# A change to a kernel

A Trainium2 kernel in raw Bass. Each change is traced through the code before it is run; then its result is given, and at the end why.

## The inputs

From the reference program:

~~~python
D_MODEL = 1024
BATCH = 1
SEQ = 256
DEPTH = 2
GRID_W = 64
N_MIXERS = 2
NA_HEADS = 16
NA_HEAD_DIM = D_MODEL // NA_HEADS
NA_KH = 8
NA_KW = 16
DA_HEADS = 8
DA_HEAD_DIM = D_MODEL // (2 * DA_HEADS)
Q_BLOCK = 128
T5_BUCKETS = 32
T5_MAX_DIST = 128
D_FF = 2816
CONV_WIDTH = 3
PLE_DIM = 256
N_NORMS = 5
N_A_LAYERS = (DEPTH + 1) // 2
N_B_LAYERS = DEPTH // 2
EPS = 1e-6
DEPTH_2 = 1
HG_HEADS = 4
HG_KDIM = 128
HG_VDIM = 128
HG_FDIM = HG_HEADS * HG_KDIM
HG_WIDTH = HG_HEADS * HG_VDIM
CHUNK = 64
MLA_HEADS = 4
Q_LORA = 256
KV_LORA = 128
NOPE_DIM = 128
ROPE_DIM = 64
V_DIM = 128
QK_DIM = NOPE_DIM + ROPE_DIM
MLA_WIDTH = MLA_HEADS * V_DIM
QBLOCK = 128
ROPE_THETA = 10000.0
MIX_WIDTH = HG_WIDTH + MLA_WIDTH
IN_SIZES = (HG_FDIM, HG_FDIM, HG_WIDTH, HG_WIDTH, Q_LORA, KV_LORA, ROPE_DIM)
IN_WIDTH = sum(IN_SIZES)
_drawn_inputs = setup_inputs
def setup_inputs(seed=0):
    out = dict(first_inputs(seed))
    for name, value in second_inputs(seed + 1).items():
        if name != "x":
            out[name + "_2"] = value
    return out
def setup_inputs(seed=0):
    import zlib
    import numpy as np
    out = dict(_drawn_inputs(seed))
    spreads = {}
    factors = {'ffn_conv_b': 3.507,
     'ln_ffn1_2': 8.0,
     'ln_mix_2': 6.291,
     'hg_out_norm_2': 26.36,
     'q_a_norm_2': 8.0,
     'kv_a_norm_2': 24.4,
     'ln_ffn2_2': 27.742,
     'ln_ple_2': 64.0,
     'ln_final_2': 8.238,
     'p_2': 3.441,
     'w_ple_gate_2': 5.162,
     'w_ple_proj_2': 3.444}
    for name, (base, spread) in spreads.items():
        noise = np.random.default_rng([zlib.crc32(name.encode()), seed]).standard_normal(out[name].shape)
        drawn = base * np.exp(spread * noise) if base else spread * noise
        out[name] = __import__('jax').numpy.asarray(drawn.astype(out[name].dtype))
    for name, factor in factors.items():
        out[name] = (out[name] * factor).astype(out[name].dtype)
    return out
~~~

## The kernel

This version passes the check below. Parts that the changes do not touch are left out, as marked.

~~~python
from contextlib import ExitStack
import math
import numpy as np
import concourse.bass as bass
from concourse import mybir
ALU = mybir.AluOpType
ACT = mybir.ActivationFunctionType
F32 = mybir.dt.float32
F32R = mybir.dt.float32r
I32 = mybir.dt.int32
AX = mybir.AxisListType
P = 128
S = 256
T = S // P
D = 1024
KT = D // P
BANK = 512
# ... lines 18 to 27 left out
WORK = 4
# ... lines 29 to 41 left out
PHASES = ["na", "ffn", "ple", "da", "ffn", "ple", "glu", "mix", "glu", "ple"]
# ... lines 43 to 55 left out
def plan(w):
    slabs = []
    G = {}
    H = {}
    B = {}
    count = {"g": 0, "h": 0, "used": 0, "down": 0, "acc": 0, "x": 0}
    evacuations, FREE = [0] * WORK, []
    ev = []
    E = {}
    cols = [0, 0]
    X = {}
    ACC = {}
    def stage(name, groups, steps=()):
        G[name] = count["g"]
        for i in range(groups):
            if i in steps:
                FREE.append(("split", count["h"] + max(n for n, at in enumerate(steps) if at == i) + 1))
            else:
                evacuations[count["g"] % WORK] += 1
                FREE.append(("read", evacuations[count["g"] % WORK]))
            count["g"] += 1
        count["h"] += len(steps)
        H[name] = count["h"]
# ... lines 79 to 83 left out
    def t_slab(mat, c0, g):
        add(mat[:, c0:c0 + 256].rearrange("(k p) n -> p k n", p=P), KT, 256, ("bank", g))
    def n_slab(mat, kh, c0, n, key):
        add(mat[kh * 512:(kh + 1) * 512, c0:c0 + n].rearrange("(k p) n -> p k n", p=P), 4, n, key)
    def acc_slabs(mat, ph):
        a = ACC[ph] = count["acc"]
        count["acc"] += 5 if PHASES[ph] == "ple" else 4
        if PHASES[ph] in ("na", "da", "mix"):
            for i, key in enumerate(("used", "used", ("acc", a + 3), ("acc", a + 4))):
                n_slab(mat, 1 - i // 2 if PHASES[ph] == "mix" else i // 2, (i % 2) * 512, 512, key)
        else:
            for i, key in enumerate(("used", ("acc", a + 3), "used", ("acc", a + 5))):
                n_slab(mat, i % 2, (i // 2) * 512, 512, key)
    def norm_stage(ph, t):
        if PHASES[ph] != "ple" and ph not in UNSCALED:
# ... lines 99 to 104 stand in the diff
        cols[1] += squares
        ev.append((n, scale, cols[1], parts))
    def normalized(name):
        count["x"] += 1
        X[name] = count["x"]
    for t in range(T):
        event(f"pre0.{t}", 1, None, 2, 2)
    for ph, kind in enumerate(PHASES):
        layer = ph // 3 if ph < 6 else 0
        if kind == "ple":
            stage(f"pp{ph}", 3)
        norm_stage(ph, 0)
        if ph == 0:
            stage("vec", 1)
        B[ph] = len(slabs)
        if kind in ("na", "da"):
# ... lines 121 to 124 left out
            for name in BANK_ORDER[ph].split():
                if name == "n1":
                    norm_stage(ph, 1)
                elif name == "taps":
                    stage("taps", 1)
                elif name[0] == "o":
# ... lines 131 to 135 left out
                    stage(f"o{ph}.{name[1]}", 2, (0, 1) * 2)
                elif name[0] in "cTV":
                    stage(f"{name[0]}{ph}.{name[1:]}", 1,
                          (0,) if name[0] == "V" and kind == "na" else ())
                else:
                    stage(f"v{ph}.{name[1:]}", 1)
            for i in range(12):
                if i in COLUMN_SLABS[ph]:
                    n = COLUMN_SLABS[ph].index(i)
# ... lines 145 to 151 left out
        elif kind in ("ffn", "glu"):
            norm_stage(ph, 1)
            stage(f"up{ph}", 2 * EARLY_UP)
            if PHASES[ph + 1] == "ple":
                stage(f"pT{ph + 1}", 1, (0,))
            stage(f"late_up{ph}", 2 * (FT - EARLY_UP))
# ... lines 158 to 164 left out
            B[f"tiles{ph}"] = (0, FT, 2 * FT, 3 * FT)[(1, 4, 6, 8).index(ph)]
# ... lines 166 to 173 left out
        elif kind == "ple":
            pr = w["ple_w_proj"][layer] if ph < 6 else w["w_ple_proj_2"][0]
            ga = w["ple_w_gate"][layer] if ph < 6 else w["w_ple_gate_2"][0]
            stage(f"last_pp{ph}", 1)
# ... lines 178 to 180 left out
        else:
# ... lines 182 to 187 left out
            stage("c0", 1)
# ... lines 189 to 191 left out
            stage("hf0", 1)
            stage("c1", 1)
            stage("hf1", 1)
# ... lines 195 to 197 left out
            stage("m", 2, (0, 1) * 3)
            stage("hq0", 1)
            t_slab(win, 0, G["hq0"])
            stage("q", 4)
            add(w["w_q_up_2"][0].rearrange("(k p) n -> p k n", p=P), 2, MLA_HEADS * QK, ("bank", G["q"] + 3))
            stage("kn", 2)
            stage("vm", 2)
            add(w["w_kv_up_2"][0].rearrange("(k p) n -> p k n", p=P), 1, MLA_HEADS * (NOPE + VD),
                ("bank", G["vm"] + 1))
            stage("hq1", 1)
            t_slab(win, 256, G["hq1"])
            stage("qt", 4)
            stage("cum", 2)
            stage("kt", 2)
            stage("hi", 2)
# ... lines 213 to 216 left out
            for u in range(MLA_HEADS):
                stage(f"T7.{u}", 1)
                if u == MLA_HEADS - 1:
                    stage("lev0", 2)
                stage(f"V7.{u}", 1)
            stage("omla", 2, (0, 1))
            for i in range(1, QUAD + 1):
                stage(f"lev{i}", 2)
            stage("cross", 1)
            stage("ho", 2)
            stage("om", 2, (0, 1))
# ... lines 228 to 233 left out
        for name in order:
            n = 3 if kind == "ple" and name == "pre1" else 2
            event(f"{name[:-1]}{ph if name[:4] == 'post' else ph + 1}.{name[-1]}", 1,
                  1.0 / D if kind == "ffn" and name[:4] == "post" else None, n, n)
    return slabs, G, H, B, ev, E, X, ACC, FREE, cols[0]
def two_blocks(nc, w, out):
    slabs, G, H, B, EV, E, X, ACC, FREE, n_cols = plan(w)
    n_slabs = len(slabs)
    ctx = ExitStack()
    with ctx:
        def sb(name, shape, dt=F32):
            return ctx.enter_context(nc.sbuf_tensor(name, shape, dt))
        def sem(name):
            return ctx.enter_context(nc.semaphore(name))
        acc = ctx.enter_context(nc.psum_tensor("acc", [P, 4, BANK], F32))
        work = ctx.enter_context(nc.psum_tensor("work", [P, WORK, BANK], F32))
# ... lines 250 to 254 left out
        pts7 = sb("pts7", [P, 2, BANK])
        hT_both = sb("hT_both", [P, KT, 2, S], F32R)
        hT_hi, hT_lo = hT_both[:, :, 0, :], hT_both[:, :, 1, :]
# ... lines 258 to 263 left out
        ident = sb("ident", [P, P])
# ... lines 265 to 290 left out
        qT, kT, vtok = z(0, 2048, (KT, S)), z(2048, 4096, (KT, S)), z(4096, 6144, (T, D))
# ... lines 292 to 295 left out
        sc, pts = z(9432, 11480, (4, BANK)), z(11480, 12504, (2, BANK))
# ... lines 297 to 306 left out
        sc7 = z(9728, 11776, (4, BANK))
# ... lines 308 to 317 left out
        junk = z(10240, 12288, (4, BANK))
# ... lines 319 to 327 left out
        bank_full = [sem(f"bank_full{i}") for i in range(WORK)]
# ... lines 329 to 341 left out
        xn_ready, x_ready = sem("xn_ready"), sem("x_ready")
        part_hi, part_ready = sem("part_hi"), sem("part_ready")
# ... lines 344 to 353 left out
        turn_full, x_quarter = sem("turn_full"), sem("x_quarter")
# ... lines 355 to 359 left out
        sems = {"used": used, "down": down_done, "acc": acc_full, "gate": gate_full}
        def full(eng, g):
            eng.wait_ge(bank_full[g % WORK], g // WORK + 1)
        def evacuated(eng, g):
            kind, n = FREE[g]
            if kind == "split":
                eng.wait_ge(part_ready, n)
            else:
                eng.wait_ge(bank_free[g % WORK], n)
        def open_bank(pe, g):
            if g >= WORK:
                evacuated(pe, g - WORK)
            return work[:, g % WORK, :]
        def released(eng, n):
            key, value = slabs[n][3]
            if key == "bank":
                full(eng, value)
            else:
                eng.wait_ge(sems[key], value)
# ... lines 379 to 382 left out
        def ple_next(ph):
            return PHASES[ph + 1] == "ple"
# ... lines 385 to 390 left out
        seen = (slice(0, S), slice(S, S + P))
# ... lines 392 to 395 left out
        def over(ap, n):
            return bass.AP(ap.tensor, ap.offset, [*ap.ap, [0, n]])
        def backwards(ap):
            step, n = ap.ap[-1]
            return bass.AP(ap.tensor, ap.offset + step * (n - 1), [*ap.ap[:-1], [-step, n]])
        NEAR = [(0, 0, 96, 63, 32), (0, 96, 32, 39, 16), (1, 0, 32, 31, 16), (1, 32, 96, 23, 0)]
        def grid_order(ap):
            return bass.AP(ap.tensor, ap.offset + S - 1, [ap.ap[0], [-1, 4], [-4, 64]])
        def window2(ap):
            return bass.AP(ap.tensor, ap.offset, [ap.ap[0], [P, 2], [1, S]])
        def bank(g, a=None):
            v = work[:, g % WORK, :]
            return v if a is None else v.rearrange("p (a b) -> p a b", a=a)
        ACC_TURN = [(ph, t) for ph, kind in enumerate(PHASES) if kind != "ple" for t in range(T)]
        BLOCKS = [0, 4, 1, 5, 2, 6, 3, 7]
        def split_order(ph):
# ... lines 412 to 419 stand in the diff
            return vecT[:, GAIN[ph] + k:GAIN[ph] + k + 1]
        def output_half(ph, q, t, j):
            src = bank(G[f"o{ph}.{q}"] + t)[:, j * 256:j * 256 + 256].rearrange("p (a b) -> p a b", a=2)
            k = 2 * j if q == 0 else 4 + 2 * j
            return backwards(src), slice(k, k + 2), slice(t * P, (t + 1) * P)
        def gate_piece(n):
            if n < 3:
                return xn[:, n // 2, (n % 2) * 512:(n % 2) * 512 + 512], acc[:, n, :]
            return xn[:, 1, 256 * n - 256:256 * n], acc[:, 6 - n, 0:256]
        def ple_index(ph):
            return (2, 5, 9).index(ph)
        UNITS = 8
        units_before = {0: 0, 3: UNITS, 7: 2 * UNITS}
        rows = [(w["norm_g"][l, i], KT) for l in range(2) for i in (0, 2, 4)]
        rows += [(w[k][0], KT) for k in ("ln_ffn1_2", "ln_mix_2", "ln_ffn2_2", "ln_ple_2")]
        rows += [(w["q_a_norm_2"][0], 2), (w["kv_a_norm_2"][0], 1), (w["da_subln_g"][0], 1)]
        starts = [sum(n for _, n in rows[:i]) for i in range(len(rows))]
        def early_rows(eng):
            for (src, n), at in zip(rows[1:7], starts[1:7]):
                eng.dma_start(vrow[at:at + n, :], src.rearrange("(r p) -> r p", p=P)).then_inc(rows_loaded, 16)
        def late_rows(eng):
            for (src, n), at in zip(rows[7:], starts[7:]):
                eng.dma_start(wrow[at - N_EARLY:at - N_EARLY + n, :], src.rearrange("(r p) -> r p", p=P))\
                    .then_inc(late_rows_loaded, 16)
        def tap_rows(eng):
            for l in range(2):
                eng.dma_start(crow[0:3 * FT, l, :], w["ffn_conv_w"][l].rearrange("k (f p) -> (k f) p", p=P))\
                    .then_inc(taps_loaded, 16)
                eng.dma_start(crow[3 * FT:4 * FT, l, :], w["ffn_conv_b"][l].rearrange("(f p) -> f p", p=P))\
                    .then_inc(taps_loaded, 16)
        def load_rpb(eng, h0, loaded, part=None):
            for a, p0, n, last_col, first_key in NEAR if part is None else NEAR[part:part + 1]:
                for r in range(4):
                    at = near_rows[p0 + r:p0 + r + 1, :, a, :]
                    src = bass.AP(w["na_rpb"].tensor, (h0 * RPB_H + 4 + r) * RPB_W + 15 - last_col + first_key,
                                  [[1, n // 4], [RPB_H * RPB_W, 8], [1, 125]])
                    eng.dma_start(bass.AP(at.tensor, at.offset, [[4 * at.ap[0][0], n // 4], [250, 8], [1, 125]]), src)\
# ... lines 457 to 459 left out
        def _(sp):
# ... lines 461 to 464 left out
            for t in range(T):
                src = w["x"][0]
                sp.dma_start(x[:, t, :],
                             bass.AP(src.tensor, src.offset + 32 * t * D, [[D, 32], [64 * D, 4], [1, D]]))\
# ... lines 469 to 489 left out
            for i, (t, q) in enumerate(((0, 0), (0, 1), (1, 1))):
                half = slice(q * 512, (q + 1) * 512)
# ... lines 492 to 495 left out
        def _(pool):
# ... lines 497 to 501 left out
            def select(view, fill, steps, last):
                for i, (base, pattern, mult, op) in enumerate(steps):
                    ins = pool.affine_select(out=view, in_=view, compare_op=op, fill=fill, base=base,
                                             pattern=pattern, channel_multiplier=mult)
                    if last is not None and i == len(steps) - 1:
# ... lines 507 to 510 left out
            def powers(name):
                while raised[0] <= names.index(name):
# ... lines 513 to 531 left out
            link(pool.memset(ident[:, :], 0.0))
            select(ident[:, :], 1.0, [(0, [[-1, P]], 1, ALU.not_equal)], ident_ready)
# ... lines 534 to 566 left out
            pool.wait_ge(x_ready, 4)
# ... lines 568 to 576 left out
            for h in range(DA_HEADS):
                pool.dma_start(bias[:, h, :], bass.AP(eb_dram.tensor, h * 512, [[1, P], [1, 384]]))\
                    .then_inc(bias_dma, 16)
            for ph in range(1, 10):
# ... lines 581 to 584 left out
                if ph == 6:
                    pool.dma_start(lbr, bass.AP(w["hg_lb_logits_2"].tensor, 0, [[0, P], [HGW, 2], [1, HGW]]))\
# ... lines 587 to 634 left out
        def _(act):
# ... lines 636 to 645 left out
            def feed_half(i):
                n = fed[0]
                size = slabs[n][1] * slabs[n][2] // 2
                half = slice(i * size, (i + 1) * size)
                act.wait_ge(landed[n % RAW], landing(n))
                if n >= RING:
                    released(act, n - RING)
                ins = act.activation(w_hi[:, n % RING, half], raw[:, n % RAW, half], ACT.Copy)
                if i == 1:
                    ins.then_inc(hi_done, 1)
                    fed[0] += 1
            def square_sum(junk, v, col, scale=1.0):
                act.activation(junk, v, ACT.Square, scale=scale, accum_out=ssq[:, col:col + 1]).then_inc(sq_done, 1)
            def split(dst, src, scale=1.0):
                act.activation(dst, src, ACT.Copy, scale=scale).then_inc(part_hi, 1)
            def tile_parts(ph, t, steps=range(8)):
                if ph < 10:
                    for i in steps:
# ... lines 664 to 674 stand in the diff
                    if q == 1 and quarters:
                        act.wait_ge(x_quarter, ple_index(ph - 1) + 1)
                    elif ph:
                        act.wait_ge(x_ready, 4 * (ph - 1) + 2 * t + min(q, 1) + 1)
                    elif q == 0:
                        act.wait_ge(x_loaded[t], 16)
                    cs = slice(256 + q * 256, 512 + q * 256) if q and quarters else slice(q * 512, (q + 1) * 512)
                    square_sum((pp if ph == 10 else xn)[:, t, cs], x[:, t, cs], E[f"pre{ph}.{t}"][1] + q, 1.0 / 32)
            def post(ph, t, qs=range(2)):
                for q in qs:
                    if ph in ACC:
# ... lines 686 to 693 left out
                    square_sum(junk[:, 2 * t + q, :], acc[:, 2 * t + q, :], E[f"post{ph}.{t}"][1] + q, scale)
# ... lines 695 to 715 left out
            def table(func):
                act.activation(spare[:, :], ident[:, 0:1], func)
            def scales_out(ph):
                act.wait_ge(scales_full, UNSCALED.index(ph) + 1)
                act.activation(rb7 if ph == 7 else rb, acc[:, 0, 0:S], ACT.Copy).then_inc(scales_ready, 1)
# ... lines 721 to 777 left out
            def evac(g, dst, src, func=ACT.Copy):
                full(act, g)
# ... lines 780 to 791 left out
            def weights_turned(ph, u):
                if u >= 2:
                    full(act, G[f"V{ph}.{u - 2}"])
# ... lines 795 to 799 left out
            def head_sums(ph, u):
                g, c = G[f"V{ph}.{u}"], E[f"o{ph}.{u // 4}"][1]
                full(act, g)
# ... lines 803 to 806 left out
            def head_out(ph, u):
                g = G[f"V{ph}.{u}"]
                o = xn[:, 1, u * P:(u + 1) * P]
                act.activation(bass.AP(o.tensor, o.offset, [o.ap[0], [-D, 2], [1, P]]), bank(g)[:, 0:S]
                               .rearrange("p (a b) -> p a b", a=2), ACT.Copy).then_inc(bank_free[g % WORK], 1)
            def turned_output(u):
                g = G[f"V0.{u}"]
                full(act, g)
                split((aux_hi if u < 4 else hT_hi)[:, u, :].rearrange("p (r c) -> p r c", r=4), grid_order(bank(g)[:, 0:S]))
            def output_parts(ph, q):
                hi = aux_hi if q == 0 else hT_hi
                for j in range(2):
                    for t in range(T):
                        src, ks, tile = output_half(ph, q, t, j)
                        if j == 0:
                            full(act, G[f"o{ph}.{q}"] + t)
                        else:
                            act.wait_ge(part_ready, H[f"o{ph}.{q}"] - 3 + t)
                        split(hi[:, ks, tile], src, subg[:, 0:1] if ph == 3 else 1.0)
# ... lines 826 to 1024 left out
            def gains(src, n):
                act.dma_start(gb[:, 0:n], bass.AP(src.tensor, src.offset, [[0, P], [1, n]])).then_inc(gb_loaded, 16)
            def mixer(b):
# ... lines 1028 to 1063 left out
                for i in range(3):
                    for t in range(T):
                        if i == 0:
                            full(act, G["m"] + t)
                        else:
                            act.wait_ge(part_ready, H["m"] - 6 + 2 * i - 1 + t)
# ... lines 1070 to 1097 left out
                for t in range(T):
                    full(act, G["hi"] + t)
# ... lines 1100 to 1110 left out
                for t in range(T):
                    full(act, G["omla"] + t)
                    split(aux_hi[:, :, t * P:(t + 1) * P], backwards(bank(G["omla"] + t, 4)))
# ... lines 1114 to 1116 left out
                for t in range(T):
                    act.activation(gate[:, t, :], acc[:, t, :], ACT.Copy, scale=root(t)).then_inc(gate_read, 1)
                act.wait_ge(dec_in, QUAD + 1)
                full(act, G["lev3"] + 1)
# ... lines 1121 to 1132 left out
                for t in range(T):
                    full(act, G["ho"] + t)
# ... lines 1135 to 1137 left out
                for t in range(T):
                    full(act, G["om"] + t)
                    split(hT_hi[:, 0:4, t * P:(t + 1) * P], bank(G["om"] + t, 4))
            act.dma_start(vrow[0:KT, :], rows[0][0].rearrange("(r p) -> r p", p=P)).then_inc(first_row, 16)
# ... lines 1142 to 1152 left out
            act.dma_start(z(11864, 12120), bass.AP(w["da_lambda"].tensor, 0, [[0, P], [1, 256]])).then_inc(lam_loaded, 16)
# ... lines 1154 to 1170 left out
            for ph, kind in enumerate(PHASES):
# ... lines 1172 to 1195 left out
        def _(dve):
# ... lines 1197 to 1216 left out
                    ins.then_inc(lo_done, 1)
                    fed[0] += 1
            def slices(n):
                return slice(0, n), slice(n, 2 * n)
            def split(lo, src, hi, n, gain=None):
                dve.wait_ge(part_hi, n)
                if gain is None:
                    ins = dve.tensor_tensor(lo, src, hi.bitcast(F32), ALU.subtract)
                else:
                    ins = dve.scalar_tensor_tensor(out=lo, in0=src, scalar=gain, in1=hi.bitcast(F32),
                                                   op0=ALU.mult, op1=ALU.subtract)
                ins.then_inc(part_ready, 1)
# ... lines 1229 to 1236 stand in the diff
                    i, c = E[f"pre{ph}.{t}"]
                    dve.wait_ge(rstd_done, i + 1)
                    for q in range(2):
                        half = slice(q * 512, (q + 1) * 512)
                        dve.tensor_scalar(xn[:, t, half], x[:, t, half], rstd[:, c:c + 1], None, ALU.mult)\
                            .then_inc(xn_ready, 1)
            def post_scaled(ph, t, qs=range(2)):
                i, c = E[f"post{ph}.{t}"]
                i_gain = {0: 0, 1: 1, 3: 2, 4: 3}[ph]
                if t == 0:
                    dve.wait_ge(gb_loaded, 16 * (i_gain + 1))
                for q in qs:
                    dve.wait_ge(sq_done, EV[i][2] - 1 + q)
                    half = slice(q * 512, (q + 1) * 512)
                    if ph in UNSCALED:
                        r = E[f"pre{ph}.{t}"][1]
                        ins = dve.scalar_tensor_tensor(out=xn[:, t, half], in0=acc[:, 2 * t + q, :],
                                                       scalar=rstd[:, r:r + 1], in1=gb[:, half],
                                                       op0=ALU.mult, op1=ALU.mult)
                    else:
                        ins = dve.tensor_tensor(xn[:, t, half], acc[:, 2 * t + q, :], gb[:, half], ALU.mult)
                if 1 in qs:
                    link(ins)
            def post_added(ph, t):
# ... lines 1261 to 1264 left out
                for q in range(2):
                    half = slice(q * 512, (q + 1) * 512)
                    dve.scalar_tensor_tensor(out=x[:, t, half], in0=xn[:, t, half], scalar=rstd[:, c:c + 1],
                                             in1=x[:, t, half], op0=ALU.mult, op1=ALU.add).then_inc(x_ready, 1)
# ... lines 1269 to 1271 left out
            def add_gated(ph, n):
                t, c = (n // 2, slice((n % 2) * 512, (n % 2) * 512 + 512)) if n < 3 else (1, slice(256 * n - 256, 256 * n))
                dve.wait_ge(sig_done, 5 * ple_index(ph) + n + 1)
                link(dve.tensor_tensor(xn[:, t, c], xn[:, t, c], pp[:, t, c], ALU.mult))
                dve.tensor_tensor(x[:, t, c], x[:, t, c], xn[:, t, c], ALU.add)\
                    .then_inc(x_quarter if n == 3 else x_ready, 1)
            def add(t, q):
                dve.wait_ge(acc_full, ACC[7] + 2 * t + q + 1)
                xv = x[:, t, q * 512:(q + 1) * 512]
                dve.tensor_tensor(xv, acc[:, 2 * t + q, :], xv, ALU.add).then_inc(x_ready, 1)
# ... lines 1282 to 1296 left out
            def first_rows_out():
# ... lines 1298 to 1300 left out
                for q in range(2):
                    half = slice(q * 512, (q + 1) * 512)
                    dve.scalar_tensor_tensor(out=xn[:, 0, half], in0=x[:, 0, half], scalar=rstd[:, c:c + 1],
                                             in1=gb[:, half], op0=ALU.mult, op1=ALU.mult).then_inc(out_ready, 1)
            def scaled_columns(c0, c1):
                if c0 == 512:
                    dve.wait_ge(x_quarter, 3)
                else:
                    dve.wait_ge(x_ready, 4 * 9 + 3 + (c0 > 512))
# ... lines 1310 to 1373 left out
            def expand(u):
# ... lines 1375 to 1378 left out
                for j in range(2):
                    src = near_rows[:, 2 * (u % 4) + j, :, :]
                    ins = dve.tensor_tensor(near[:, u % 2, j, :].rearrange("p (a c r) -> p a c r", a=2, r=4),
                                            bass.AP(src.tensor, src.offset, [src.ap[0], [125, 2], [1, 32], [RPB_W, 4]]),
                                            bass.AP(m.tensor, m.offset, [m.ap[0], [32, 2], [1, 32], [0, 4]]), ALU.add)
# ... lines 1384 to 1555 left out
            def ffn(ph, kind):
# ... lines 1557 to 1562 left out
                for c in range(FT):
# ... lines 1564 to 1571 left out
                    if c == 0:
                        dve.wait_ge(scales_ready, UNSCALED.index(ph) + 1)
# ... lines 1574 to 1615 left out
                def added(t, qs=range(2)):
                    for q in qs:
                        dve.wait_ge(down_done, d0 + FT - 1 + 2 * t + q)
                        xv = x[:, t, q * 512:(q + 1) * 512]
                        dve.scalar_tensor_tensor(out=xv, in0=acc[:, 2 * t + q, :], scalar=half_r[:, t:t + 1], in1=xv,
                                                 op0=ALU.mult, op1=ALU.add).then_inc(x_ready, 1)
# ... lines 1622 to 1640 left out
            def mixer(b):
# ... lines 1642 to 1704 left out
                def query(i):
                    g = G[f"hq{i}"]
                    full(dve, g)
                    dve.wait_ge(scales_ready, UNSCALED.index(7) + 1)
# ... lines 1709 to 1754 left out
                for t in range(T):
                    tile = slice(t * P, (t + 1) * P)
                    split(aux_lo[:, :, tile], backwards(bank(G["omla"] + t, 4)), aux_hi[:, :, tile], H["omla"] - 1 + t)
# ... lines 1758 to 1786 left out
                for t in range(T):
                    tile = slice(t * P, (t + 1) * P)
                    split(hT_lo[:, 0:4, tile], bank(G["om"] + t, 4), hT_hi[:, 0:4, tile], H["om"] - 1 + t)
            g = G["vec"]
            full(dve, g)
            dve.tensor_copy(vecT[:, 0:KT], bank(g)[:, 0:KT]).then_inc(bank_free[g % WORK], 1)
# ... lines 1793 to 1840 left out
            def taps_out():
# ... lines 1842 to 1845 left out
                full(dve, g)
                dve.tensor_copy(convT[:, :, :], bank(g)[:, 0:2 * N_CONV].rearrange("p (l c) -> p l c", l=2))
                dve.tensor_copy(vecT[:, N_EARLY:N_VEC], bank(g)[:, 2 * N_CONV:2 * N_CONV + N_VEC - N_EARLY])
                dve.tensor_copy(vecT[:, KT:N_EARLY], bank(g)[:, 2 * N_CONV + N_VEC - N_EARLY + KT:2 * N_CONV + N_VEC])\
# ... lines 1850 to 1852 left out
            for ph, kind in enumerate(PHASES):
# ... lines 1854 to 1873 left out
        def _(pe):
            def product3(dst, stationary, moving, first, last):
                pe.matmul(dst, stationary[0], moving[0], start=first, stop=False)
# ... lines 1877 to 1884 left out
            hT, aux = (hT_hi, hT_lo), (aux_hi, aux_lo)
            every = slice(None)
            def cols(i, n=P):
                return slice(i * n, (i + 1) * n)
            def turn(g, blocks):
                b = open_bank(pe, g)
                for i, v in enumerate(blocks):
                    rows, width = v.shape
                    ins = pe.transpose(b[0:width, i * P:i * P + rows], v, ident[0:rows, 0:rows])
                ins.then_inc(bank_full[g % WORK], 1)
            def columns(g, n):
                v, b = slab(n), open_bank(pe, g)
                for c in range(2):
                    for k in range(KT):
                        ins = product3(b[:, cols(c, S)], both(v, every, k, cols(c)), both(hT, every, k, every),
                                       k == 0, k == KT - 1)
                ins.then_inc(bank_full[g % WORK], 1)
            def turn_x(ph, t):
                if ph == 10:
                    return
                if PHASES[ph] == "ple":
                    b = [open_bank(pe, G[f"n{ph}.{t}"] + i) for i in range(2)]
# ... lines 1907 to 1929 stand in the diff
                    i, c = E[f"pre{ph}.{t}"]
                    pe.wait_ge(rstd_done, i + 1)
                    ins = pe.transpose(acc[:, 0, cols(t)], over(rstd[:, c], P), ident[:, :])
                ins.then_inc(scales_full, 1)
            def keep_busy(n):
                for _ in range(n):
                    pe.matmul(work[:, WORK - 1, 0:P], ident[:, :], ident[:, :], start=True, stop=True)
            def turn_taps():
                pe.wait_ge(taps_loaded, 16 * 4)
                g = G["taps"]
                d = open_bank(pe, g)
                for l in range(2):
                    pe.transpose(d[:, l * N_CONV:(l + 1) * N_CONV], crow[0:N_CONV, l, :],
                                 ident[0:N_CONV, 0:N_CONV])
                n = N_VEC - N_EARLY
                pe.wait_ge(late_rows_loaded, 16 * 6)
                pe.transpose(d[:, 2 * N_CONV:2 * N_CONV + n], wrow[0:n, :], ident[0:n, 0:n])
                pe.wait_ge(rows_loaded, 16 * 6)
                ins = pe.transpose(d[:, 2 * N_CONV + n:2 * N_CONV + N_VEC], vrow[0:N_EARLY, :],
                                   ident[0:N_EARLY, 0:N_EARLY])
                ins.then_inc(bank_full[g % WORK], 1)
            def rows(g, n, width):
                for kh in range(2):
                    v = slab(n + kh)
                    for t in range(T):
                        b = open_bank(pe, g + t) if kh == 0 else work[:, (g + t) % WORK, :]
# ... lines 1956 to 1958 left out
                        if kh == 1:
                            ins.then_inc(bank_full[(g + t) % WORK], 1)
                        elif t == 1:
                            ins.then_inc(used, 1)
            def value_rows(ph, half, kh, t, ks=range(4)):
                v, g = slab(B[ph] + VALUE_SLABS[ph][half] + kh), G[f"v{ph}.{half}.{t}"]
                b = open_bank(pe, g) if kh == 0 else work[:, g % WORK, :]
# ... lines 1966 to 1972 left out
                if kh == 1:
                    ins.then_inc(bank_full[g % WORK], 1)
                elif t == 1:
                    ins.then_inc(used, 1)
            def acc_piece(n, t, half, kh, first, last):
                v = slab(n)
                for k in range(4):
                    ins = product3(acc[:, 2 * t + half, :], both(hT, every, 4 * kh + k, cols(t)),
                                   both(v, every, k, every), first and k == 0, last and k == 3)
                return ins
            def gate_pieces(ph, n):
                for t in range(T):
                    for i in range(4 if t == 0 else 2):
                        half, kh = i // 2, i % 2
                        v = slab(n + i)
                        for k in range(4):
                            if half == 0:
                                split_done(pe, ph, t, 4 * kh + k)
                            ins = product3(acc[:, 2 * t + half, :], both(hT, every, 4 * kh + k, cols(t)),
# ... lines 1992 to 2000 left out
                for j in range(2):
# ... lines 2002 to 2005 left out
                    for kh in range(2):
# ... lines 2007 to 2009 left out
                        for k in range(4):
                            ins = product3(acc[:, 3 - j, 0:256], both(hT, every, 4 * kh + k, cols(1)),
# ... lines 2012 to 2016 left out
            def half_columns(ph, n):
                v, g = slab(B[ph] + COLUMN_SLABS[ph][n // 2]), G[f"c{ph}.{n}"]
                b = open_bank(pe, g)
                for k in range(KT):
                    ins = product3(b[:, 0:S], both(v, every, k, cols(n % 2)), both(hT, every, k, every),
                                   k == 0, k == KT - 1)
                ins.then_inc(bank_full[g % WORK], 1)
            def first_rows(t, kh):
                g = G[f"v0.0.{t}"]
                b = open_bank(pe, g) if kh == 0 else work[:, g % WORK, :]
                for i in range(4):
# ... lines 2028 to 2034 left out
                    for part in (hT_hi, hT_lo):
                        pe.matmul(b, part[:, k, cols(t)], w_hi[:, kh, cols(i, 512)],
                                  start=kh == 0 and i == 0 and part is hT_hi, stop=False)
                if t == 0 and kh == 1:
                    turn_x(0, 1)
                for i in range(4):
                    if t == 0 and i % 2 == 0:
                        pe.wait_ge(lo_done if i else half_lo, kh + 1)
                    ins = pe.matmul(b, hT_hi[:, BLOCKS[4 * kh + i], cols(t)], w_lo[:, kh, cols(i, 512)],
                                    start=False, stop=kh == 1 and i == 3)
                if kh == 1:
                    ins.then_inc(bank_full[g % WORK], 1)
                elif t == 1:
                    ins.then_inc(used, 1)
            def unit_scores(ph, u):
# ... lines 2050 to 2053 left out
                for a in range(2):
                    for j in range(2):
                        p = slice(j * 64, j * 64 + 64)
                        if ph == 0:
                            ins = pe.matmul(acc[:, score_bank(u) + j, cols(a)], qT[p, u, cols(1 - a)],
                                            kT[p, u, cols(1 - a)], start=True, stop=True)
                        else:
                            ins = pe.matmul(acc[:, score_bank(u) + j, cols(a, S)], qT[p, u, cols(1 - a)], kT[p, u, :],
                                            start=True, stop=True)
                if ph == 0:
                    for a, p0 in ((0, 96), (1, 0)):
                        for j in range(2):
                            p = slice(j * 64, j * 64 + 64)
                            q0 = (1 - a) * P + p0
                            ins = pe.matmul(acc[p0:p0 + 32, score_bank(u) + j, cols(a)], qT[p, u, q0:q0 + 32],
# ... lines 2069 to 2077 left out
            def unit_values(ph, u):
# ... lines 2079 to 2094 left out
                ins.then_inc(bank_full[g % WORK], 1)
# ... lines 2096 to 2099 left out
            def output_piece(ph, kh, t, half, ks=range(4)):
# ... lines 2101 to 2104 left out
                for k in ks:
                    if half == 0 and ph == 0:
                        pe.wait_ge(part_ready, H[f"V0.{4 * kh + k}"])
                    elif half == 0 and k % 2 == 0:
                        pe.wait_ge(part_ready, H[f"o{ph}.{kh}"] - 3 + k + t)
# ... lines 2110 to 2239 left out
            def ffn(ph):
# ... lines 2241 to 2253 left out
                def second_tile(c):
                    v = [slab(b0 + i) for i in range(2)]
                    d = [work[:, (up_bank(ph, c) + i) % WORK, :] for i in range(2)]
                    for n, (k, i) in enumerate(FIRST_UP if c == 0 else [(k, i) for i in range(2) for k in range(KT)]):
# ... lines 2258 to 2266 left out
                            if last:
                                ins.then_inc(bank_full[(up_bank(ph, c) + i) % WORK], 1)
                def up(c):
                    g, n = up_bank(ph, c), b0 + 3 * (c // 2) - (c >= 2)
                    for i in range(2):
# ... lines 2272 to 2278 left out
                        ins.then_inc(bank_full[(g + i) % WORK], 1)
# ... lines 2280 to 2307 left out
                if ple_next(ph):
                    pe.wait_ge(part_ready, H[f"pT{ph + 1}"])
                    v = slab(B[ph + 1])
                    for i in range(4):
# ... lines 2312 to 2318 left out
                        ins.then_inc(bank_full[g % WORK], 1)
            def mixer(b):
                def tile_rows(g, n, width, t, kh):
# ... lines 2322 to 2327 left out
                    if kh == 1:
                        ins.then_inc(bank_full[g % WORK], 1)
                    elif t == 1:
                        ins.then_inc(used, 1)
                def first_latents(part):
# ... lines 2333 to 2338 left out
                    if part == 1:
                        ins.then_inc(bank_full[G["c0"] % WORK], 1)
# ... lines 2341 to 2372 left out
                def outputs(u):
# ... lines 2374 to 2379 left out
                    ins.then_inc(bank_full[g % WORK], 1)
                def level(i):
# ... lines 2382 to 2384 left out
                    for j in range(2):
# ... lines 2386 to 2396 left out
                        ins.then_inc(bank_full[g % WORK], 1)
                n = B["wo7"]
                def late_piece(t, half, ks=range(4)):
                    if t == 0 and half == 0:
                        pe.wait_ge(part_ready, H["omla"])
# ... lines 2402 to 2423 left out
                pe.wait_ge(part_ready, H["m"])
                v = slab(b + 5)
                for t in range(T):
                    for i, (c0, c1) in enumerate(((0, 512), (512, 768))):
# ... lines 2428 to 2432 left out
                        ins.then_inc(bank_full[g % WORK], 1)
                v = slab(b + 6)
                for i in range(2):
# ... lines 2436 to 2440 left out
                    ins.then_inc(bank_full[g % WORK], 1)
                vv = [u[:, 0, :].rearrange("p (h c) -> p h c", h=MLA_HEADS)[:, :, NOPE:NOPE + VD] for u in v]
                for t in range(T):
                    g = G["vm"] + t
                    d = open_bank(pe, g).rearrange("p (h c) -> p h c", h=MLA_HEADS)
                    product3(d, both(aux, every, 2, cols(t)), vv, True, True).then_inc(bank_full[g % WORK], 1)
# ... lines 2447 to 2455 left out
                for i in range(2):
# ... lines 2457 to 2461 left out
                    ins.then_inc(bank_full[g % WORK], 1)
# ... lines 2463 to 2506 left out
                ins.then_inc(bank_full[g % WORK], 1)
# ... lines 2508 to 2510 left out
                for t in range(T):
# ... lines 2512 to 2519 left out
                    ins.then_inc(bank_full[(G["ho"] + t) % WORK], 1)
# ... lines 2521 to 2526 left out
                for t in range(T):
                    pe.wait_ge(part_ready, H["om"] - 1 + t)
# ... lines 2529 to 2570 left out
~~~

## The check

Each version is built for the chip and then run in the instruction-level simulator with its race detector on. The run must end, and the outputs must be finite and agree with the reference within bounds. A version can fail by a data race, a semaphore race, a deadlock, NaN or inf, wrong values, a read of memory that it has not written, or a refusal by the build. The simulator fills memory that was never written with NaN and refuses most reads of bytes that still belong to an earlier tile.

## Change 1, to the kernel above

~~~diff
--- before.py
+++ after.py
@@ -99,6 +99,8 @@
             count["x"] += 2
             X[f"n{ph}.{t}"] = count["x"]
         stage(f"n{ph}.{t}", 2 if PHASES[ph] == "ple" else 0, (0, 1) * 4)
+        if PHASES[ph] == "ple":
+            FREE[-2] = FREE[-1]
     def event(name, n, scale, squares, parts=1):
         E[name] = (len(ev), cols[0])
         cols[0] += parts * n
@@ -412,8 +414,13 @@
             return list(range(KT)) if PHASES[ph] == "ple" else BLOCKS
         FIRST_UP = [(k, i) for ks in (BLOCKS[:4], BLOCKS[4:]) for i in range(2) for k in ks]
         def turned_block(ph, t, step):
-            half = acc[:, 2 * t + step % 2, :] if (ph, t) in ACC_TURN else bank(G[f"n{ph}.{t}"] + step % 2)
-            return half[:, step // 2 * P:(step // 2 + 1) * P]
+            k, g = split_order(ph)[step], G[f"n{ph}.{t}"] % WORK
+            if (ph, t) in ACC_TURN:
+                return acc[:, 2 * t:2 * t + 2, k * 64:(k + 1) * 64]
+            first = work[:, g, k * 64:(k + 1) * 64]
+            return bass.AP(first.tensor, first.offset, [first.ap[0], [((g + 1) % WORK - g) * BANK, 2], [1, 64]])
+        def tile_block(v, k, t):
+            return v[:, k, t * P:(t + 1) * P].rearrange("p (r c) -> p r c", r=2)
         def split_done(eng, ph, t, k):
             eng.wait_ge(part_ready, H[f"n{ph}.{t}"] - 8 + split_order(ph).index(k) + 1)
         def gains_of(ph, k):
@@ -664,11 +671,12 @@
                         if i >= 2:
                             act.wait_ge(part_ready, H[f"n{ph}.{t}"] - 8 + i - 1)
                         elif (ph, t) in ACC_TURN:
-                            act.wait_ge(turn_full, 2 * ACC_TURN.index((ph, t)) + i + 1)
+                            act.wait_ge(turn_full, 2 * ACC_TURN.index((ph, t)) + 2)
                         else:
-                            full(act, G[f"n{ph}.{t}"] + i)
+                            full(act, G[f"n{ph}.{t}"])
+                            full(act, G[f"n{ph}.{t}"] + 1)
                         k = split_order(ph)[i]
-                        split(hT_hi[:, k, t * P:(t + 1) * P], turned_block(ph, t, i), gains_of(ph, k))
+                        split(tile_block(hT_hi, k, t), turned_block(ph, t, i), gains_of(ph, k))
             def pre(ph, t, qs=None):
                 quarters = ph and PHASES[ph - 1] == "ple" and t == 1
                 for q in range(3 if quarters else 2) if qs is None else qs:
@@ -1229,8 +1237,8 @@
             def tile_parts(ph, t, steps=range(8)):
                 if ph < 10:
                     for i in steps:
-                        k, tile = split_order(ph)[i], slice(t * P, (t + 1) * P)
-                        split(hT_lo[:, k, tile], turned_block(ph, t, i), hT_hi[:, k, tile],
+                        k = split_order(ph)[i]
+                        split(tile_block(hT_lo, k, t), turned_block(ph, t, i), tile_block(hT_hi, k, t),
                               H[f"n{ph}.{t}"] - 8 + i + 1, gains_of(ph, k))
             def normed(ph, t):
                 if f"n{ph}.{t}" in X:
@@ -1907,23 +1915,25 @@
                     for k in range(KT):
                         if k % 4 == 0:
                             pe.wait_ge(x_ready, 4 * (ph - 1) + 2 * t + k // 4 + 1)
-                        ins = pe.transpose(b[k % 2][:, cols(k // 2)], x[:, t, cols(k)], ident[:, :])
-                        if k >= KT - 2:
-                            ins.then_inc(bank_full[(G[f"n{ph}.{t}"] + k % 2) % WORK], 1)
+                        for r in range(2):
+                            some = cols(r, 64)
+                            ins = pe.transpose(b[r][:, cols(k, 64)], x[some, t, cols(k)], ident[some, some])
+                            if k == KT - 1:
+                                ins.then_inc(bank_full[(G[f"n{ph}.{t}"] + r) % WORK], 1)
                     return
                 for q in range(2):
                     if ph in UNSCALED:
-                        whole = PHASES[ph - 1] == "ple" and t == 1
-                        if whole:
+                        if PHASES[ph - 1] == "ple" and t == 1:
                             pe.wait_ge(x_quarter, ple_index(ph - 1) + 1)
-                        pe.wait_ge(x_ready, 4 * (ph - 1) + 2 * t + (2 if whole else q + 1))
+                        pe.wait_ge(x_ready, 4 * (ph - 1) + 2 * t + 2)
                         src = x
                     else:
                         pe.wait_ge(xn_ready, X[f"n{ph}.{t}"] - 1 + q)
                         src = xn
-                    b = acc[:, 2 * t + q, :]
-                    for i in range(4):
-                        ins = pe.transpose(b[:, cols(i)], src[:, t, cols(4 * q + i)], ident[:, :])
+                    for k in range(4 * q, 4 * q + 4):
+                        for r in range(2):
+                            some = cols(r, 64)
+                            ins = pe.transpose(acc[:, 2 * t + r, cols(k, 64)], src[some, t, cols(k)], ident[some, some])
                     ins.then_inc(turn_full, 1)
             def turn_scales(ph):
                 for t in range(T):
~~~

### Trace

**Step 1. The diff, hunk by hunk.**
- `norm_stage`: for "ple" phases, `FREE[-2] = FREE[-1]`. This touches the release count of the first of the two work banks of `n{ph}.{t}`.
- `turned_block`: a block is now `[128, 2, 64]` over two PSUM banks (`acc` 2t and 2t+1, or two work banks). Before, it was `[128, 128]` in the one bank `step % 2`. `tile_block` is new: a `[128, 2, 64]` view of a 128-column slice.
- ScalarE `tile_parts`: steps 0 and 1 wait for `turn_full` at 2·index+2, or for both work banks. Source and destination use the new views.
- VectorE `tile_parts`: same views. Its wait on `part_hi` is unchanged.
- `turn_x`, ple branch: 16 transposes of 64 rows, half r into bank r, with `bank_full` raised at the last k.
- `turn_x`, acc branch: `x_ready` is awaited at +2 for both q, and transposes of half r go to `acc` bank 2t+r. `turn_full` still rises once per q.

**Step 2. Is each new transpose well formed?** `pe.transpose(acc[:, 2 * t + r, cols(k, 64)], src[some, t, cols(k)], ident[some, some])`: the input is `[64, 128]`, the identity `[64, 64]` and the output `[128, 64]`. For r=1, input and identity both start at partition 64, and `ident[64:128, 64:128]` is an identity. Over k=0, 3, 7 the columns are 0–63, 192–255 and 448–511, so a bank fills to exactly 512 fp32. Half r holds tokens 64r to 64r+63 of block k. `tile_block` splits its 128 columns as `(r c)` with r=2, so token 64r+c lands at 64r+c. The values agree.

**Step 3. Do the two row halves collide on TensorE?** The Trainium skill's PSUM page says different row tiles may not write one bank at the same time. Here r=0 (rows 0–63) always writes bank 2t or b[0], and r=1 always writes bank 2t+1 or b[1]. Each bank sees a single row tile in this loop, so nothing collides here.

**Step 4. Is bank 2t+1 free when q=0 writes it?** In the acc branch the first q now writes both banks. For the unscaled phases `4 * (ph - 1) + 2 * t + 2` waits for both residual adds of tile t, which are the last readers of banks 2t and 2t+1. After a ple phase with t=1 there are five adds, of which n=3 raises `x_quarter` and the other four raise `x_ready`. The wait at 4 plus `x_quarter` covers all five. For the scaled phases, `xn_ready` follows `rstd_done`, which follows the squares of all of x, and those follow `x_ready` for both halves. Closed.

**Step 5. Is the release in the ple branch right?** Before, steps `(0, 1) * 4` gave release counts 7 and 8 within the stage. Both banks are now read until step 8, and the assignment sets both to 8. `FREE[-2]` and `FREE[-1]` are this stage's two entries, because `stage` has just appended two groups. The new AP has step `((g + 1) % WORK - g) * BANK`: 512 for g=0, 1, 2 and −1536 for g=3, which leads from bank 3 to bank 0. That stays inside `work`. Closed.

**Step 6. Is all the data there at the first read?** ScalarE step 0 awaits `turn_full` 2·index+2, which is 2 for (0,0). Both halves of the transposes have then completed. In the work branch both `full` waits stand before the split. VectorE follows through `part_hi`. Closed.

**Step 7. Who reads which bank when, between ScalarE and VectorE?** Run ph=0, t=0, where H is 8, so `H - 8` is 0.
- ScalarE step 0: waits `turn_full` ≥ 2, reads `acc` banks 0 and 1, raises `part_hi` to 1.
- VectorE step 0: waits `part_hi` ≥ 1, reads `acc` banks 0 and 1 as `src`, raises `part_ready` to 1.
- ScalarE step 1: i is 1, so its wait is again `turn_full` ≥ 2, already met. It reads banks 0 and 1 at once. Nothing orders it against VectorE step 0.
- ScalarE step 2: waits `part_ready` ≥ `0 + 2 - 1` = 1, so VectorE step 0 is done. VectorE step 1, released by `part_hi` ≥ 2, may still be reading banks 0 and 1.
- ScalarE step 7: waits `part_ready` ≥ 6, so VectorE steps 0–5 are done and step 6 is not.

**Step 8. What did that lag of two do before?** In the old `turned_block`, step i read bank `step % 2`. ScalarE step 1 read bank 1 while VectorE step 0 read bank 0. ScalarE step 2 returned to bank 0 only after `part_ready` ≥ 1. The wait kept the engines on alternate banks. The `"m"` and `output_parts` loops have the same shape: the next read of a bank awaits `part_ready` of that bank's previous step. With both banks in every step, a lag of two permits what it used to exclude.

**Step 9. Is reading against reading a conflict?** The columns differ (block `BLOCKS[1]` = 4 at 256–319 against block 0 at 0–63), and both only read. The Trainium skill's PSUM page states that ScalarE-read with VectorE-read on one bank × 32-partition quadrant raises `PSUM_COLLISION`, disjoint columns included, that colliding readers mostly get wrong data, and that PSUM must be guarded by bank × quadrant. Both reads cover all 128 partitions, hence all four quadrants. No other printed wait of ScalarE stands between its steps 0 and 1. `gains_of` only selects a column of `vecT`. The suspicion holds.

**Step 10. The ple branch.** There, too, step 1 waits only for `full` of the two banks, while VectorE step 0 reads both. The same pair is unordered in every phase and tile. The callers of `tile_parts` are left out. A caller that interposes a wait between every two steps is not visible, and the function's own waits keep the old lag.

**Step 11. Remaining places.** `split_done` counts per step as before, since the number and order of steps are unchanged. `turn_scales` writes `acc` bank 0; its order after the splits lies in lines left out. `turn_full` still gains 2 per tile, so counts do not drift and no wait is starved.

**Step 12. Weighing.** Values, counts, releases and TensorE's banks hold. What does not hold is the alternation of banks: from the first turned tile, ScalarE's step i+1 and VectorE's step i read the same two PSUM banks with nothing ordering them. This is met before any output exists. The forecast is a PSUM bank conflict reported as a race; the remaining doubt is whether the detector counts two reads.

Verdict before the run: it fails with a data race (chance of passing: 10 in 100).

### Result

The version failed with a data race.

~~~text
PsumBankConflict: PSUM bank conflict (core 0): DVE READ(acc) and the earlier Activation READ(acc) both use PSUM bank 0, partitions 0-31, and nothing orders them: the earlier instruction is Activation instruction #7 and engine DVE is only synchronized with Activation instructions through #6.
Prior Instruction I-973 : ACT Activation wait:S[turn_full]>=2 out=[dt.float32r@hT_both_set+2048:[[4096, 128], [1, 128]]] in=[dt.float32@acc_set+256:[[2048, 128], [512, 2], [1, 64]], 0, dt.float32@vecT_set+4:[[84, 128], [1, 1]], 0] func=ActivationFunctionType.Copy  update:S[part_hi]++1
Current Instruction I-2983 : DVE TensorScalarPtr wait:S[part_hi]>=1 out=[dt.float32r@hT_both_set+256:[[4096, 128], [1, 128]]] in=[dt.float32@acc_set:[[2048, 128], [512, 2], [1, 64]], dt.float32@vecT_set:[[84, 128], [1, 1]], dt.float32@hT_both_set:[[4096, 128], [1, 128]]] op0=AluOpType.mult reverse0=False op1=AluOpType.subtract reverse1=False apply_transpose=False is_tensor_scalar_addr=False is_scalar_tensor_tensor=True is_tensor_tensor_scan=False negate_second_output=False  update:S[part_ready]++1
~~~

## Trying a fix

Step 7 found this. Activation I-973 is step 1 (acc offset 256, block 4); DVE I-2983 is step 0 (offset 0), waiting only for part_hi 1. Both read bank 0. Each ScalarE step after the first needs part_ready of VectorE's previous step, in both branches.

~~~diff
--- before.py
+++ after.py
@@ -669,6 +669,6 @@
                 if ph < 10:
                     for i in steps:
-                        if i >= 2:
-                            act.wait_ge(part_ready, H[f"n{ph}.{t}"] - 8 + i - 1)
+                        if i >= 1:
+                            act.wait_ge(part_ready, H[f"n{ph}.{t}"] - 8 + i)
                         elif (ph, t) in ACC_TURN:
                             act.wait_ge(turn_full, 2 * ACC_TURN.index((ph, t)) + 2)
~~~

ScalarE step i now waits until VectorE steps 0 to i-1 are done, and VectorE step i already waits for ScalarE step i, so their reads alternate in acc and work banks. No count changes. The risk is a deadlock if a left-out caller makes VectorE wait, before step i, for ScalarE work placed after step i+1. A left-out user of bank 0 that relied on its release at step 6 could also show. Both seem less likely than a pass. Chance of passing: 79 in 100.

The patched version passed the check.

The run confirms that the added order breaks no handshake that it met and starves no wait (the patched version was not run on a chip). The patch cures the fault: every step of both engines reads both banks on all 128 partitions, so in this layout no read of one engine may overlap a read of the other, and the added wait orders them. The two-bank views stay; the overlap of one step's VectorE read with ScalarE's next step goes. The work-bank branch shares the wait, though no run tested it alone. The forecast's risks were guesses at left-out lines.

## Why change 1 failed

The deciding rule is from the Trainium skill's PSUM page: two different engines on one bank × quadrant at once conflict, even when both read and their columns are disjoint. Before the change, `step % 2` chose the bank, so a lag of two guarded each return to it. The page measured `PSUM_COLLISION` and mostly wrong data for overlapping ScalarE and VectorE reads, so a chip would be harmed when the reads overlap.

The trace in hindsight. Steps 7, 8 and 9 decided it and hold: the unordered pair, the lag that no longer protects, and the rule. Step 4 is false in "both residual adds of tile t, which are the last readers of banks 2t and 2t+1": `post_added` and `add_gated` read `xn`, not `acc`; of the printed residual adds, only `added` and `add` read `acc`. Phase 1 follows `post_added`, whose tile's `acc` reads lie earlier, in `square_sum` and `post_scaled`. Step 4's "those follow `x_ready` for both halves" is also false for phase 0, where `pre` waits for `x_loaded` instead. Step 10 rested on left-out callers and step 11 on the left-out ordering of `turn_scales`. The first result settles step 12's doubt: the detector does count two reads; for the first tile it also shows that no caller's wait ordered the pair. The patched version's pass shows that the rest of the change had no fault that this check reports.

To carry over. When a block read by both ScalarE and VectorE is widened from one PSUM bank to two, recheck the lag in their handshake: a lag of two steps protects only reads that alternate between banks or quadrants, and reads of one bank × quadrant by two engines also conflict when nothing orders them.
